# A modulated mixer and gated feed-forward block with RMS normalisations

A Trainium2 kernel in Tile, and a series of changes to it. Each change is traced through the code, then its result is given.

The kernel takes 2048 tokens of width 1024 as two batches of two 512-token blocks: modulation and RMS norm, a convolution and spatial-gate mixer, a gated feed-forward layer, and a final norm. Projections run on the tensor engine as three float32r matmuls over high and low halves, and the feed-forward matmuls use seven-product (Winograd-type) block sums whose right operands and down-projection weight sums are staged in the DRAM tiles `hd`, `gd` and `sd`. All PSUM tiles share tag `ps` with eight slots; SBUF work shares tags such as `t` (17 slots), `panel` (14), `w` (6), `raw` (4) and `x` (4). Generators such as `ffn_inputs` are advanced by `next` between products, so that their loads, sums and stores overlap the matmuls. Data dependencies are derived from the order of accesses in the code, and slots of a tag go to tiles in the order of their first writes.

## The inputs

The reference program's inputs, by name, type and shape:

~~~text
x: float32 [1, 2048, 1024]
c: float32 [1, 1024]
w_mod: float32 [1, 1024, 6144]
b_mod: float32 [1, 6144]
norm_mix: float32 [1, 1024]
w_in: float32 [1, 1024, 2560]
conv_w: float32 [1, 3, 512]
v_norm: float32 [1, 512]
w_s: float32 [1, 8, 128, 128]
b_s: float32 [1, 8, 128]
out_norm_a: float32 [1, 512]
out_norm_b: float32 [1, 512]
w_out: float32 [1, 1024, 1024]
norm_ffn: float32 [1, 1024]
w_up: float32 [1, 1024, 5632]
w_down: float32 [1, 2816, 1024]
norm_final: float32 [1024]
~~~

## The kernel

This version passes the check below.

~~~python
from contextlib import ExitStack, nullcontext
import concourse.bass as bass
import concourse.tile as tile
from concourse import mybir
from concourse.masks import make_identity
from concourse._compat import with_exitstack
F32 = mybir.dt.float32
F32R = mybir.dt.float32r
AF = mybir.ActivationFunctionType
ALU = mybir.AluOpType
P = 128
S = 2048
D = 1024
CW = 512
FF = 2816
HD = 64
NH = 8
Q = 512
NQ = S // Q
NB = 2
QB = NQ // NB
KT = D // P
CT = CW // P
NJ = FF // P
NPR = NJ // 2
EPS = 1e-6
HS = 0.375 ** 0.2
V_NMIX, V_NFFN, V_NFIN, V_ONA, V_ONB, V_CW, V_BMOD, V_BS = 0, 8, 16, 24, 28, 32, 44, 92
NVEC = 100
U_CONV, U_V, U_U, U_OUT, U_FF = 0, 12, 16, 20, 28
NU = U_FF + 3 * NJ
LEFT = {"P1": "A11", "P2": "A12", "P3": "S4", "P4": "A22", "P5": "S1", "P6": "S2", "P7": "S3"}
RIGHT = {"P1": "B11", "P2": "B21", "P3": "B22", "P4": "T4", "P5": "T1", "P6": "T2", "P7": "T3"}
RIGHTS = tuple(RIGHT.values())
@with_exitstack
def trunk_kernel(
    ctx: ExitStack,
    tc: tile.TileContext,
    xT: bass.AP,
    crow: bass.AP,
    wpair: bass.AP,
    wmodT: bass.AP,
    vecs: bass.AP,
    vnorm: bass.AP,
    wsT: bass.AP,
    wts: bass.AP,
    outT: bass.AP,
):
    nc = tc.nc
    const = ctx.enter_context(tc.tile_pool(name="const", bufs=1))
    pool = ctx.enter_context(tc.tile_pool(name="pool", bufs=1))
    psum = ctx.enter_context(tc.tile_pool(name="psum", bufs=8, space=bass.MemoryType.PSUM))
    gd = [{n: tc.dram_tile([P, NB, Q], F32, name=f"gd_{p}_{n}") for n in RIGHTS} for p in range(NPR)]
    sd = [tc.dram_tile([P, 4, 512], F32, name=f"sd_{p}") for p in range(NPR)]
    hd = [{n: tc.dram_tile([P, 4, Q], F32, name=f"hd_{b}_{n}") for n in RIGHTS} for b in range(NB)]
    xd = [[tc.dram_tile([P, 4, Q], F32, name=f"xd_{b}_{k}") for k in range(4)] for b in range(NB)]
    rd = [[tc.dram_tile([P, Q], F32, name=f"rd_{b}_{i}") for i in range(QB)] for b in range(NB)]
    def ps_tile(name):
        return psum.tile([P, Q], F32, tag="ps", name=name)
    def panel(name, shape, dt=F32R):
        return pool.tile(shape, dt, tag="panel", name=name, bufs=14)
    def xslot(name, shape, dt=F32):
        return pool.tile(shape, dt, tag="x", name=name, bufs=4)
    def wslot(name):
        return pool.tile([P, 2, 512], F32R, tag="w", name=name, bufs=6)
    def rawslot(name):
        return pool.tile([P, 1024], F32, tag="raw", name=name, bufs=4)
    def tmx(name):
        return pool.tile([P, Q + 2], F32, tag="t", name=name, bufs=17)
    def tmp(name):
        return tmx(name)[:, :Q]
    vec = const.tile([P, NVEC], F32, name="vec")
    ident = const.tile([P, P], F32, name="ident")
    ones_r = {n: const.tile([P, P], F32R, name=f"ones_{n}") for n in (D, CW)}
    for n, ones in ones_r.items():
        nc.vector.memset(ident, 1.0 / n)
        nc.vector.tensor_copy(ones, ident)
    ones_d = ones_r[D].bitcast(F32)
    eps_t = const.tile([P, 1], F32, name="eps_t")
    nc.vector.memset(eps_t, EPS * HS ** -2)
    make_identity(nc, ident)
    mod = const.tile([P, 48], F32, name="mod")
    gain = const.tile([P, 2, KT], F32, name="gain")
    halo = const.tile([P, CT, 2], F32, name="halo")
    nc.vector.memset(halo, 0.0)
    vn_b = const.tile([P, CW], F32, name="vn_b")
    def vcol(i):
        return vec[:, i:i + 1]
    def gcol(dt):
        return mod[:, 40 + dt:41 + dt]
    def rsqrt_into(r, ms, n):
        nc.scalar.activation(r, ms, AF.Abs_reciprocal_sqrt, bias=eps_t, scale=HS ** -2)
        y = tmp("y")[:, :n]
        a = tmp("a")[:, :n]
        nc.vector.tensor_mul(y, r, r)
        nc.vector.scalar_tensor_tensor(out=y, in0=ms, scalar=EPS, in1=y, op0=ALU.add, op1=ALU.mult)
        nc.vector.scalar_tensor_tensor(
            out=a, in0=y, scalar=-10.0 / 3.0 * HS ** 2, in1=y, op0=ALU.add, op1=ALU.mult
        )
        nc.vector.scalar_tensor_tensor(out=r, in0=a, scalar=5.0 * HS ** 4, in1=r, op0=ALU.add, op1=ALU.mult)
    def square_into(acc, src, first, add=None):
        if first:
            square = nc.scalar.activation(acc, src, AF.Square)
        else:
            sq = tmp("sq")[:, :src.shape[-1]]
            square = nc.scalar.activation(sq, src, AF.Square)
            (add or nc.vector).tensor_add(acc, acc, sq)
        return square.ins
    def rms_finish(ms, n, name):
        r = tmp(f"R_{name}")[:, :n]
        rsqrt_into(r, ms, n)
        return r
    def rms_sum(sums, name, add=None):
        total = sums[0]
        for t in sums[1:]:
            (add or nc.gpsimd).tensor_add(total, total, t)
        hi, lo = [pool.tile([P, Q + 2], F32R, tag="t", name=f"{k}_{name}", bufs=17)[:, :Q] for k in ("hi", "lo")]
        nc.scalar.copy(hi, total)
        nc.vector.tensor_sub(lo, total, hi.bitcast(F32))
        return hi, lo
    def rms_rows(halves, n, name):
        ms = ps_tile(f"ms_{name}")
        for k, h in enumerate(halves):
            nc.tensor.matmul(ms, ones_r[n], h, start=k == 0, stop=k == 1)
        return rms_finish(ms, Q, name)
    def split(dst, src, sub=None):
        nc.scalar.copy(dst[:, 0, :], src)
        (sub or nc.vector).tensor_sub(dst[:, 1, :], src, dst[:, 0, :].bitcast(F32))
    last = {}
    def load_raw(u, name):
        raw = rawslot(f"raw_{name}")
        last["load"] = nc.sync.dma_start(raw, wts[u]).ins
        return raw
    def halves(u, name, slot=None):
        raw = load_raw(u, name)
        out = []
        for k in range(2):
            w = (slot or wslot)(f"w_{name}_{k}")
            split(w, raw[:, k * 512:k * 512 + 512])
            out.append(w)
        return out
    def mm3(ps, l_hi, l_lo, r_hi, r_lo, start, stop, onto=False):
        nc.tensor.matmul(ps, l_hi, r_hi, start=start, stop=False, skip_group_check=onto)
        nc.tensor.matmul(ps, l_hi, r_lo, start=False, stop=False, skip_group_check=onto)
        nc.tensor.matmul(ps, l_lo, r_hi, start=False, stop=stop, skip_group_check=onto)
    def project(ps, ws, hq, kts=range(KT)):
        for kt in kts:
            w = ws[kt // 4]
            ksl = slice(kt % 4 * P, kt % 4 * P + P)
            mm3(ps, w[:, 0, ksl], w[:, 1, ksl], hq[kt][:, 0, :], hq[kt][:, 1, :], kt == 0, kt == KT - 1)
    cw = xslot("cw", [P, 2, D])
    cb = cw[:, 0, :]
    def add_bias(t):
        nc.vector.tensor_add(mod[:, t:t + 1], mod[:, t:t + 1], vcol(V_BMOD + t))
    def modulation(t, w):
        nc.vector.scalar_tensor_tensor(
            out=w, in0=w, scalar=1.0, in1=cb, op0=ALU.mult, op1=ALU.mult, accum_out=mod[:, t:t + 1]
        )
        add_bias(t)
    def gains(i, g0, kt):
        nc.vector.scalar_tensor_tensor(
            out=gain[:, i, kt:kt + 1], in0=mod[:, 24 * i + 8 + kt:24 * i + 9 + kt], scalar=1.0,
            in1=vcol(g0 + kt), op0=ALU.add, op1=ALU.mult,
        )
    todo = list(range(16, 48))
    def more_modulation(n):
        for _ in range(min(n, len(todo))):
            t = todo.pop(0)
            raw = rawslot(f"wm_{t}")
            nc.sync.dma_start(raw, wmodT[t - 16])
            modulation(t, raw)
            if 32 <= t < 40:
                gains(1, V_NFFN, t - 32)
    def scaled(dst, src, r, i, kt):
        nc.vector.scalar_tensor_tensor(
            out=dst, in0=src, scalar=gain[:, i, kt:kt + 1], in1=r, op0=ALU.mult, op1=ALU.mult
        )
    def shifted(h, u, i, kt):
        sh = mod[:, 24 * i + kt:24 * i + kt + 1]
        nc.scalar.activation(h[:, 0, :], u, AF.Identity, bias=sh)
        nc.vector.scalar_tensor_tensor(
            out=h[:, 1, :], in0=u, scalar=sh, in1=h[:, 0, :].bitcast(F32), op0=ALU.add, op1=ALU.subtract
        )
    def load_x(q):
        xs = []
        for kt in range(KT):
            xt = tmx(f"xin_{q}_{kt}")[:, :Q]
            nc.sync.dma_start(xt, xT[q, :, kt, :])
            xs.append(xt)
        return xs
    def x_squares(q, xs, add=None):
        acc = tmp(f"acc_sx_{q}")
        for kt in range(KT):
            square_into(acc, xs[kt], kt == 0, add)
        return acc
    def hi_lo_views(name, n):
        out = []
        for k in range(n // 2):
            t = panel(f"{name}_{k}", [P, 2, 2, Q])
            out += [t[:, 0], t[:, 1]]
        return out
    class Inputs:
        def __init__(self, q):
            self.q, self.h, self.t = q, [], None
        def add(self, src, r, kt, busy=False):
            if kt % 2 == 0:
                self.t = panel(f"h_{self.q}_{kt}", [P, 2, 2, Q])
            h = self.t[:, kt % 2]
            if busy:
                nc.gpsimd.tensor_mul(src, src, r)
                nc.scalar.activation(src, src, AF.Identity, bias=mod[:, kt:kt + 1], scale=gain[:, 0, kt:kt + 1])
                split(h, src)
            else:
                u = tmp(f"u_{self.q}_{kt}")
                scaled(u, src, r, 0, kt)
                shifted(h, u, 0, kt)
            self.h.append(h)
            return h
    class Conv:
        def __init__(self, b):
            self.b = b
            self.ya = None
            self.begun = set()
        def gate(self, ct, i, cg, hc, bg):
            b = self.b
            if self.ya is None:
                self.ya = [xslot(f"ya_{b}_{k}", [P, 4, Q]) for k in range(QB)]
                self.acc = [tmp(f"acc_sa_{b}_{k}") for k in range(QB)]
            cgs = tmp(f"cg_{b}_{ct}_{i}")
            nc.scalar.copy(cgs, cg)
            z = tmx(f"z_{b}_{ct}_{i}")
            nc.vector.tensor_copy(z[:, 0:2], halo[:, ct, :])
            nc.vector.tensor_mul(z[:, 2:], hc, cgs)
            nc.vector.tensor_copy(halo[:, ct, :], z[:, Q:Q + 2])
            t = tmp(f"cv_{b}_{ct}_{i}")
            nc.scalar.mul(t, z[:, 0:Q], vcol(V_CW + ct))
            for k in (1, 2):
                nc.vector.scalar_tensor_tensor(
                    out=t, in0=z[:, k:k + Q], scalar=vcol(V_CW + 4 * k + ct), in1=t,
                    op0=ALU.mult, op1=ALU.add,
                )
            y = self.ya[i][:, ct, :]
            nc.vector.tensor_mul(y, bg, t)
            square_into(self.acc[i], y, i not in self.begun)
            self.begun.add(i)
        def total(self):
            self.sums = [rms_sum([acc], f"a{self.b}_{i}") for i, acc in enumerate(self.acc)]
        def normalise(self, i):
            r = rms_rows(self.sums[i], CW, f"a{self.b}_{i}")
            for ct in range(CT):
                nc.vector.tensor_mul(self.ya[i][:, ct, :], self.ya[i][:, ct, :], r)
        def split(self, i):
            views = hi_lo_views(f"ya_{self.b}_{i}", CT)
            for ct in range(CT):
                scaled_split(views[ct], self.ya[i][:, ct, :], vcol(V_ONA + ct))
            return views
    def scaled_split(h, src, col):
        nc.scalar.mul(h[:, 0, :], src, col)
        nc.vector.scalar_tensor_tensor(
            out=h[:, 1, :], in0=src, scalar=col, in1=h[:, 0, :].bitcast(F32), op0=ALU.mult, op1=ALU.subtract
        )
    def token_rms(t, name):
        n = Q // P
        ms = pool.tile([P, n], F32, tag="ms", name=f"ms_{name}", bufs=1)
        for c in range(n):
            sq = tmp(f"sq_{name}")
            nc.scalar.activation(sq, t[:, c, :], AF.Square, accum_out=ms[:, c:c + 1])
        nc.vector.tensor_scalar_mul(ms, ms, 1.0 / CW)
        r = pool.tile([P, n], F32, tag="rt", name=f"rt_{name}", bufs=2)
        rsqrt_into(r, ms, n)
        return r
    def token_major(u0, hqs, outs, name, after=lambda kt: None):
        pss = [[ps_tile(f"{name}_{i}_{c}") for c in range(Q // P)] for i in range(len(hqs))]
        for kt in range(KT):
            if kt % 2 == 0:
                ws = halves(u0 + kt // 2, f"{name}_{kt // 2}")
            w = ws[kt % 2]
            for i, hq in enumerate(hqs):
                for c in range(Q // P):
                    csl = slice(c * P, c * P + P)
                    mm3(pss[i][c], hq[kt][:, 0, csl], hq[kt][:, 1, csl], w[:, 0, :], w[:, 1, :],
                        kt == 0, kt == KT - 1)
            after(kt)
        for i, out in enumerate(outs):
            for c in range(Q // P):
                nc.scalar.activation(out[:, c, :], pss[i][c], AF.Gelu_apprx_tanh)
    def spatial_gate(u, vn, ws_sb, name):
        for hp in range(NH // 2):
            ps = ps_tile(f"mx_{name}_{hp}").rearrange("p (h c d) -> p h c d", h=2, d=HD)
            for k in range(2):
                h = 2 * hp + k
                dsl = slice(h * HD, h * HD + HD)
                nc.tensor.matmul(ps[:, k], ws_sb[:, h * P:h * P + P], vn[:, :, dsl], start=True, stop=True)
            for k in range(2):
                h = 2 * hp + k
                dsl = slice(h * HD, h * HD + HD)
                nc.vector.scalar_tensor_tensor(
                    out=u[:, :, dsl], in0=ps[:, k], scalar=vcol(V_BS + h), in1=u[:, :, dsl],
                    op0=ALU.add, op1=ALU.mult,
                )
        r = token_rms(u, f"y_{name}")
        for c in range(Q // P):
            nc.vector.tensor_scalar_mul(u[:, c, :], u[:, c, :], r[:, c:c + 1])
    def channel_major(y, name):
        out = hi_lo_views(f"yb_{name}", CT)
        for ct in range(CT):
            ps = ps_tile(f"tr_{name}_{ct}")
            for c in range(Q // P):
                csl = slice(c * P, c * P + P)
                nc.tensor.transpose(ps[:, csl], y[:, c, ct * P:ct * P + P], ident)
            scaled_split(out[ct], ps, vcol(V_ONB + ct))
        return out
    def spatial_weights(dst):
        nc.sync.dma_start(dst.rearrange("p (h i) -> p h i", h=NH), wsT)
        nc.gpsimd.affine_select(
            out=dst.rearrange("p (h i) -> p h i", h=NH), in_=dst.rearrange("p (h i) -> p h i", h=NH),
            compare_op=ALU.is_ge, fill=0.0, base=0, pattern=[[0, NH], [1, P]], channel_multiplier=-1,
        )
    def mixer(b, hT, conv, ws_sb, step):
        vn = [panel(f"v_{b}_{i}", [P, 4, Q], F32) for i in range(QB)]
        conv.total()
        token_major(U_V, hT, vn, f"v{b}", lambda kt: (more_modulation(2), step()))
        for i in range(QB):
            conv.normalise(i)
        for i, v in enumerate(vn):
            r = token_rms(v, f"v{b}_{i}")
            for c in range(Q // P):
                nc.vector.scalar_tensor_tensor(
                    out=v[:, c, :], in0=v[:, c, :], scalar=r[:, c:c + 1], in1=vn_b, op0=ALU.mult, op1=ALU.mult
                )
        us = [panel(f"u_{b}_{i}", [P, 4, Q], F32) for i in range(QB)]
        y = []
        token_major(U_U, hT[:1], us[:1], f"u{b}_0", lambda kt: (more_modulation(1), step()))
        spatial_gate(us[0], vn[0], ws_sb, f"{b}_0")
        y.append(conv.split(0))
        def after(kt):
            step()
            if kt == 5:
                y[0] += channel_major(us[0], f"{b}_0")
        token_major(U_U, hT[1:], us[1:], f"u{b}_1", after)
        spatial_gate(us[1], vn[1], ws_sb, f"{b}_1")
        y.append(conv.split(1))
        return y, lambda: channel_major(us[1], f"{b}_1")
    def out_proj(b, y, late, step):
        xt = [xslot(f"x1_{b}_{k}", [P, 2, 2, Q]) for k in range(4)]
        for k in range(4):
            for d in range(2):
                nc.sync.dma_start(xt[k][:, d], xT[QB * b:QB * b + QB, :, 2 * k + d, :].rearrange("q p c -> p q c"))
        x1 = [xt[dt // 2][:, dt % 2] for dt in range(KT)]
        for i in range(QB):
            acc = tmp(f"s1_{b}_{i}")
            for dt in range(KT):
                ws = halves(U_OUT + dt, f"o{b}_{i}_{dt}")
                ps = ps_tile(f"o{b}_{i}_{dt}")
                project(ps, ws, y[i])
                x = x1[dt][:, i]
                nc.vector.scalar_tensor_tensor(
                    out=x, in0=ps, scalar=mod[:, 16 + dt:17 + dt], in1=x, op0=ALU.mult, op1=ALU.add
                )
                nc.sync.dma_start(xd[b][dt // 2][:, 2 * (dt % 2) + i, :], x)
                if dt < KT - 1:
                    square_into(acc, x, dt == 0)
                else:
                    sq = tmp("sq")
                    nc.scalar.activation(sq, x, AF.Square)
                if (i, dt) == (0, 1):
                    y[1] += late()
                step()
            late_rms.append((b, i, rms_sum([acc, sq], f"1{b}_{i}")))
    late_rms = []
    def finish_rms():
        for b, i, sums in late_rms:
            r = rms_rows(sums, D, f"1{b}_{i}")
            nc.sync.dma_start(rd[b][i], r)
        late_rms.clear()
    class Late:
        def __init__(self):
            self.stores = []
        def put(self, dst, t):
            self.stores.append((dst, t))
        def flush(self):
            with tc.issue_after(last["load"]):
                for dst, t in self.stores:
                    nc.sync.dma_start(dst, t)
            self.stores = []
    def ffn_inputs(b):
        late = Late()
        def put(name, kt, t):
            late.put(hd[b][name][:, kt, :], t)
        def get(i, kt):
            t = tmp(f"b_{b}_{i}_{kt}")
            nc.sync.dma_start(t, xd[b][kt // 2][:, 2 * (kt % 2) + i, :])
            return t
        def scale(i, t):
            nc.gpsimd.tensor_mul(t, t, rs[i])
        def shift(kt, t):
            nc.scalar.activation(
                t, t, AF.Identity, bias=mod[:, 24 + kt:25 + kt], scale=gain[:, 1, kt:kt + 1]
            )
        rs = [tmp(f"r_{b}_{i}") for i in range(QB)]
        for i in range(QB):
            nc.sync.dma_start(rs[i], rd[b][i])
        yield
        for kt in range(4):
            late.flush()
            b11, t1 = get(0, kt), get(1, kt)
            yield
            scale(0, b11)
            scale(1, t1)
            yield
            shift(kt, b11)
            shift(kt, t1)
            put("B11", kt, b11)
            t2 = get(1, kt + 4)
            yield
            late.flush()
            nc.gpsimd.tensor_sub(t1, t1, b11)
            put("T1", kt, t1)
            scale(1, t2)
            yield
            late.flush()
            shift(kt + 4, t2)
            put("B22", kt, t2)
            b21 = get(0, kt + 4)
            yield
            late.flush()
            scale(0, b21)
            yield
            shift(kt + 4, b21)
            put("B21", kt, b21)
            nc.gpsimd.tensor_sub(t2, t2, t1)
            put("T2", kt, t2)
            yield
            late.flush()
            nc.gpsimd.tensor_sub(b11, t2, b11)
            put("T3", kt, b11)
            yield
            late.flush()
            nc.gpsimd.tensor_sub(b21, b21, t2)
            put("T4", kt, b21)
            yield
        late.flush()
    def down_sums():
        late = Late()
        def get(p, name):
            t = tmp(f"{name}_d{p}")
            u = U_FF + 3 * (2 * p + int(name[2]) - 1) + 2
            nc.sync.dma_start(t, wts[u][:, 512 * (int(name[1]) - 1):][:, :512])
            return t
        def put(p, name, t):
            late.put(sd[p][:, ("S2", "S1", "S4", "S3").index(name), :], t)
        for p in range(NPR):
            a21, a22, a11 = [get(p, n) for n in ("A21", "A22", "A11")]
            nc.gpsimd.tensor_add(a21, a21, a22)
            put(p, "S1", a21)
            nc.gpsimd.tensor_sub(a11, a21, a11)
            put(p, "S2", a11)
            yield
            late.flush()
            nc.gpsimd.tensor_sub(a22, a22, a11)
            put(p, "S3", a22)
            a12 = get(p, "A12")
            nc.gpsimd.tensor_sub(a12, a12, a11)
            put(p, "S4", a12)
            yield
            late.flush()
    ORDER_UP = ("P1", "P5", "P6", "P2", "P7", "P3", "P4")
    BACKGROUND_0, BACKGROUND_1 = (1, 2, 4, 5), (2, 5)
    ORDER_DOWN = ("P1", "P6", "P7", "P4", "P5", "P3", "P2")
    class Panel:
        def __init__(self, b):
            self.b, self.t = b, {}
        def load(self, name):
            self.raw = []
            for kt in range(4):
                raw = tmp(f"raw_{name}_{self.b}_{kt}")
                nc.sync.dma_start(raw, hd[self.b][name][:, kt, :])
                self.raw.append(raw)
        def split(self, name):
            self.t[name] = hi_lo_views(f"{name}_{self.b}", 4)
            for kt in range(4):
                split(self.t[name][kt], self.raw[kt])
        def steps(self):
            for p in ORDER_UP:
                self.load(RIGHT[p])
                yield
                self.split(RIGHT[p])
                yield
    class Up:
        def __init__(self, b, j, t):
            self.b, self.j, self.t = b, j, t
            self.w, self.ps = {}, {}
            self.rg, self.ru = [load_raw(U_FF + 3 * j + k, f"gu{b}_{j}_{k}") for k in range(2)]
            self.sx = {}
        def put(self, name, src):
            if name[0] == "A":
                self.w[name] = wslot(f"{name}_{self.b}_{self.j}")
            else:
                k = "S1S2S3S4".index(name) // 4
                if k not in self.sx:
                    self.sx[k] = xslot(f"ws_{self.b}_{self.j}_{k}", [P, 2, 2, 512], F32R)
                self.w[name] = self.sx[k][:, int(name[1]) % 2]
            split(self.w[name], src)
        def weights(self, p):
            a11, a12, a21, a22 = self.rg[:, :512], self.rg[:, 512:], self.ru[:, :512], self.ru[:, 512:]
            if p == "P1":
                self.put("A11", a11)
                nc.gpsimd.tensor_add(a21, a21, a22)
                nc.gpsimd.tensor_sub(a11, a21, a11)
            elif p == "P5":
                self.put("S1", a21)
                nc.gpsimd.tensor_sub(a21, a22, a11)
            elif p == "P6":
                self.put("S2", a11)
            elif p == "P2":
                self.put("A12", a12)
                nc.gpsimd.tensor_sub(a12, a12, a11)
            elif p == "P7":
                self.put("S3", a21)
            elif p == "P3":
                self.put("S4", a12)
            else:
                self.put("A22", a22)
        def product(self, p):
            n = f"{self.b}_{self.j}"
            bank = {"P5": "d", "P3": "d", "P2": "e"}.get(p, "a")
            first = p in ("P1", "P5", "P2")
            if first:
                self.ps[bank] = ps_tile(f"gu{n}_{bank}")
            ps = self.ps[bank]
            w, t = self.w[LEFT[p]], self.t[RIGHT[p]]
            for kt in range(4):
                ksl = slice(kt * P, kt * P + P)
                mm3(ps, w[:, 0, ksl], w[:, 1, ksl], t[kt][:, 0, :], t[kt][:, 1, :],
                    first and kt == 0, kt == 3, not first)
            return getattr(self, "after_" + p)()
        def copy(self, name, bank):
            t = tmp(f"{name}_{self.b}_{self.j}")
            return t, nc.scalar.copy(t, self.ps[bank]).ins
        def after_P1(self):
            self.s, ins = self.copy("s", "a")
            return ins
        def after_P5(self):
            self.c22, ins = self.copy("c22", "d")
            return ins
        def after_P6(self):
            self.u, ins = self.copy("u", "a")
            return ins
        def after_P2(self):
            nc.vector.tensor_add(self.s, self.ps["e"], self.s)
            return nc.scalar.activation(self.s, self.s, AF.Silu).ins
        def after_P7(self):
            return nc.vector.tensor_add(self.c22, self.ps["a"], self.c22).ins
        def after_P3(self):
            nc.vector.tensor_add(self.u, self.ps["d"], self.u)
            nc.scalar.activation(self.u, self.u, AF.Silu)
            return nc.vector.tensor_mul(self.c22, self.c22, self.u).ins
        def after_P4(self):
            return nc.vector.tensor_mul(self.s, self.ps["a"], self.s).ins
    class Pair:
        def __init__(self, b, p, t):
            self.b, self.p = b, p
            self.us = [Up(b, 2 * p + k, t) for k in range(2)]
        def weights(self, prod):
            for u in self.us:
                u.weights(prod)
        def product(self, prod):
            for u in self.us:
                ins = u.product(prod)
            return ins
        def put(self, name, g):
            nc.sync.dma_start(gd[self.p][name][:, self.b, :], g)
        def sums(self):
            (b11, t1), (b21, b22) = [(u.s, u.c22) for u in self.us]
            nc.gpsimd.tensor_sub(t1, t1, b11)
            self.t2 = tmp(f"t2_{self.b}_{self.p}")
            nc.gpsimd.tensor_sub(self.t2, b22, t1)
        def stores(self):
            (b11, t1), (b21, b22) = [(u.s, u.c22) for u in self.us]
            for name, g in (("B11", b11), ("B21", b21), ("B22", b22), ("T1", t1), ("T2", self.t2)):
                self.put(name, g)
            nc.gpsimd.tensor_sub(b11, self.t2, b11)
            nc.gpsimd.tensor_sub(b21, b21, self.t2)
        def last_stores(self):
            self.put("T3", self.us[0].s)
            self.put("T4", self.us[1].s)
    def ups(panels, begin, backgrounds):
        todo = [(b, p) for b in range(NB) for p in range(NPR)]
        pair, before = begin, None
        for n, (b, p) in enumerate(todo):
            after = Pair(*todo[n + 1], panels[todo[n + 1][0]].t) if n + 1 < len(todo) else None
            bg = backgrounds[b]
            due = pair.due
            for k, prod in enumerate(ORDER_UP):
                ins = pair.product(prod)
                with tc.issue_after(ins):
                    if k == 0 and due:
                        pair.weights(due)
                    if k and after:
                        after.weights(ORDER_UP[k - 1])
                if p == NPR - 1 and b + 1 < NB:
                    if k:
                        panels[b + 1].split(RIGHT[ORDER_UP[k - 1]])
                    panels[b + 1].load(RIGHT[prod])
                elif p == 0 and b and k == 0:
                    panels[b].split(RIGHT[ORDER_UP[-1]])
                if before:
                    if k == 0:
                        before.sums()
                    if k == 3:
                        with tc.issue_after(last["load"]):
                            before.stores()
                    if k == 5:
                        with tc.issue_after(last["load"]):
                            before.last_stores()
                if k in (BACKGROUND_0, BACKGROUND_1)[b]:
                    next(bg, None)
            if after:
                after.due = ORDER_UP[-1]
            if p == NPR - 1:
                for _ in bg:
                    pass
            before, pair = pair, after
        return before
    def down(last_pair):
        x, ps = [[] for _ in range(NB)], {}
        fs = [Finish(b, x[b]) for b in range(NB)]
        def left(prod, p):
            w = wslot(f"{LEFT[prod]}_d{p}")
            name = LEFT[prod]
            if name[0] == "A":
                src = wts[U_FF + 3 * (2 * p + int(name[2]) - 1) + 2][:, 512 * (int(name[1]) - 1):][:, :512]
            else:
                src = sd[p][:, ("S2", "S1", "S4", "S3").index(name), :]
            raw = tmp(f"raw_{name}_d{p}")
            last["load"] = nc.sync.dma_start(raw, src).ins
            split(w, raw)
            return w
        def right(prod, p):
            t = panel(f"{RIGHT[prod]}_d{p}", [P, 2, NB * Q])
            raw = rawslot(f"raw_{RIGHT[prod]}_d{p}")
            nc.sync.dma_start(raw, gd[p][RIGHT[prod]].rearrange("p b q -> p (b q)"))
            split(t, raw)
            return [t[:, :, b * Q:b * Q + Q] for b in range(NB)]
        def products(prod, p, b, w, t, first, ss=range(4)):
            for s in ss:
                ssl = slice(s * P, s * P + P)
                mm3(ps[b, s], w[:, 0, ssl], w[:, 1, ssl], t[:, 0, :], t[:, 1, :],
                    first and p == 0, p == NPR - 1, not first)
        def update(b, s, hi, i):
            dt = s + 4 * hi
            nc.vector.scalar_tensor_tensor(
                out=x[b][dt][:, i], in0=ps[b, s], scalar=gcol(dt), in1=x[b][dt][:, i], op0=ALU.mult, op1=ALU.add
            )
        lands = {"P1": (0, 0), "P6": (0, 1), "P7": (1, 1), "P4": (1, 0), "P5": (1, 1), "P3": (0, 1)}
        early = {("P1", p): (left("P1", p), right("P1", p)) for p in range(3)}
        last_pair.sums()
        last_pair.stores()
        last_pair.last_stores()
        for prod in ORDER_DOWN[:-1]:
            first = prod in ("P1", "P5")
            if first:
                for b in range(NB):
                    for s in range(4):
                        ps[b, s] = ps_tile(f"d_{prod}_{b}_{s}")
            for p in range(NPR):
                w, t = early.pop((prod, p), None) or (left(prod, p), right(prod, p))
                for b in range(NB):
                    products(prod, p, b, w, t[b], first)
                if prod == "P1" and 2 <= p < 10:
                    b, k = (p - 2) % 2, (p - 2) // 2
                    xt = (panel if b else xslot)(f"x2_{b}_{k}", [P, 2, 2, Q], F32)
                    with tc.issue_after(last["load"]):
                        nc.sync.dma_start(xt.rearrange("p a q c -> p (a q) c"), xd[b][k])
                    x[b] += [xt[:, 0], xt[:, 1]]
                if p in (3, 7) and prod in ("P5", "P3"):
                    fs[p // 4].squares(int(prod == "P3"), range(4, KT))
            for b in range(NB):
                for s in range(4):
                    update(b, s, *lands[prod])
        lag = 6
        rights, lefts = {}, {}
        for n in range(NPR + lag):
            while len(rights) < min(n + 3, NPR):
                rights[len(rights)] = right("P2", len(rights))
            for b in range(NB):
                p = n - b * lag
                for k in range(5 if n == NPR + 1 else 3):
                    if 0 <= p + k < NPR and (b, p + k) not in lefts:
                        lefts[b, p + k] = left("P2", p + k)
                if p == 0:
                    for s in range(4):
                        ps[b, s] = ps_tile(f"d_P2_{b}_{s}")
                if 0 <= p < NPR - 3 * b:
                    products("P2", p, b, lefts[b, p], rights[p][b], True)
            if n == 0:
                for f in fs:
                    f.squares(1, range(4))
                    f.add_up(1)
            if n in (2, 4):
                fs[n // 2 - 1].normalise(1)
            if n == NPR - 1:
                for s in range(4):
                    update(0, s, 0, 0)
                    fs[0].square(0, s)
                fs[0].add_up(0, nc.vector)
            if n == NPR + 1:
                fs[0].normalise(0, spare=True)
        for s in range(4):
            for p in range(NPR - 3, NPR):
                products("P2", p, 1, lefts[1, p], rights[p][1], True, [s])
            update(1, s, 0, 0)
            fs[1].square(0, s)
            if s < 3:
                nc.vector.tensor_add(fs[1].sums[0][0], fs[1].sums[0][0], fs[1].sums[0][s + 1])
        ms = ps_tile("ms_last")
        nc.tensor.matmul(ms, ones_d, fs[1].sums[0][0], start=True, stop=False)
        nc.tensor.matmul(ms, ones_d, fs[1].sums[0][4], start=False, stop=True)
        fs[1].normalise(0, rms_finish(ms, Q, "last"))
    class Finish:
        def __init__(self, b, x):
            self.b, self.x, self.sums, self.total = b, x, {}, {}
        def add_up(self, i, add=None):
            self.total[i] = rms_sum(self.sums[i], f"f{self.b}_{i}", add)
        def square(self, i, dt):
            sq = tmp("sq")
            nc.scalar.activation(sq, self.x[dt][:, i], AF.Square)
            self.sums.setdefault(i, []).append(sq)
        def squares(self, i, dts=range(KT)):
            acc = tmp(f"sf_{self.b}_{i}")
            for dt in dts:
                square_into(acc, self.x[dt][:, i], dt == dts[0], nc.gpsimd)
            self.sums.setdefault(i, []).append(acc)
        def normalise(self, i, r=None, spare=False):
            if r is None:
                r = rms_rows(self.total[i], D, f"f{self.b}_{i}")
            for dt in range(KT):
                xi = self.x[dt][:, i]
                if spare:
                    nc.scalar.mul(xi, xi, vcol(V_NFIN + dt))
                    nc.gpsimd.tensor_mul(xi, xi, r)
                else:
                    nc.vector.scalar_tensor_tensor(
                        out=xi, in0=xi, scalar=vcol(V_NFIN + dt), in1=r, op0=ALU.mult, op1=ALU.mult
                    )
                nc.sync.dma_start(outT[QB * self.b + i, :, dt, :], xi)
    def start():
        n = 8
        nc.scalar.activation(mod[:, 0:1], eps_t, AF.Silu)
        c_sb = rawslot("c_sb")[:1, :]
        nc.sync.dma_start(c_sb, crow)
        xs = load_x(0)
        nc.sync.dma_start(vec, vecs)
        cps = [ps_tile(f"c_{k}") for k in range(2)]
        for k in range(2):
            nc.tensor.matmul(cps[k], ones_d[:1, :], c_sb[:, k * Q:k * Q + Q], start=True, stop=True)
        ms = ps_tile("ms_x0")
        conv = Conv(0)
        pss = [ps_tile(f"c0_{u}_0") for u in range(n)]
        acc = tmp("sx_0")
        for kt in range(KT):
            square = square_into(acc, xs[kt], kt == 0)
            if kt in (3, 5):
                k = (kt - 3) // 2
                with tc.issue_after(square):
                    nc.scalar.activation(cb[:, k * Q:k * Q + Q], cps[k], AF.Silu, scale=float(D))
        nc.tensor.matmul(ms, ones_d, acc, start=True, stop=True)
        h0 = Inputs(0)
        for kt in range(KT):
            pair = xslot(f"wp_{kt}", [P, 2, D])
            nc.sync.dma_start(pair, wpair[kt])
            raw = rawslot(f"raw_c0_k{kt}")
            nc.sync.dma_start(
                raw.rearrange("p (u c) -> p u c", u=n),
                wts[U_CONV:U_CONV + n, :, kt * P:kt * P + P].rearrange("u p c -> p u c"),
            )
            if kt == 0:
                nc.gpsimd.tensor_mul(pair[:, 0, :], pair[:, 0, :], cb)
                nc.scalar.activation(pair[:, 0, :], pair[:, 0, :], AF.Copy, accum_out=mod[:, 0:1])
            else:
                with tc.issue_after(head) if kt == 1 else nullcontext():
                    modulation(kt, pair[:, 0, :])
            with tc.issue_after(head) if kt == 1 else nullcontext():
                modulation(8 + kt, pair[:, 1, :])
            gains(0, V_NMIX, kt)
            w = panel(f"c0_k{kt}", [P, 2, 1024])
            split(w, raw, nc.gpsimd)
            if kt == 0:
                r = rms_finish(ms, Q, "x0")
                with tc.issue_after(nc.cur_bb.bb.instructions[-1]):
                    add_bias(0)
            h = h0.add(xs[kt], r, kt)
            head = nc.cur_bb.bb.instructions[-1]
            for u in range(n):
                sl = slice(u * P, u * P + P)
                mm3(pss[u], w[:, 0, sl], w[:, 1, sl], h[:, 0, :], h[:, 1, :], kt == 0, kt == KT - 1)
        xs = []
        for k in range(2):
            half = panel(f"x_1_{k}", [P, 4, Q], F32)
            nc.sync.dma_start(half, xT[1, :, 4 * k:4 * k + 4, :])
            xs += [half[:, t, :] for t in range(4)]
        total = rms_sum([x_squares(1, xs)], "x1")
        row = {(u, 0): ps for u, ps in enumerate(pss)}
        def unit(u, i, h, ws=None):
            ws = ws or halves(U_CONV + u, f"c0_{u}_{i}")
            row[u, i] = ps_tile(f"c0_{u}_{i}")
            project(row[u, i], ws, h)
        def gate(ct, i):
            conv.gate(ct, i, *[row[3 * ct + k, i] for k in range(3)])
        gate(0, 0)
        gate(1, 0)
        unit(8, 0, h0.h)
        r = rms_rows(total, D, "x1")
        h1 = Inputs(1)
        for kt in range(KT):
            h1.add(xs[kt], r, kt)
        gate(2, 0)
        spatial_weights(cw[:, 1, :])
        nc.sync.dma_start(vn_b, vnorm.partition_broadcast(P))
        for u in (9, 10, 11):
            unit(u, 0, h0.h)
        gate(3, 0)
        for u in (9, 10, 11, 8, 6, 7, 0, 1, 2, 3, 4, 5):
            unit(u, 1, h1.h)
            more_modulation(1)
            if u in (11, 7, 2, 5):
                gate(u // 3, 1)
        return [h0.h, h1.h], conv, cw[:, 1, :]
    def prepare(b, hT):
        for i in range(QB):
            q = QB * b + i
            with tc.issue_after(last["load"]):
                xs = load_x(q)
            yield
            h = Inputs(q)
            hT.append(h.h)
            acc = tmp(f"sx_{q}")
            for kt in range(KT):
                square_into(acc, xs[kt], kt == 0, nc.gpsimd)
                yield
            total = rms_sum([acc], f"x{q}")
            for _ in range(4):
                yield
            r = rms_rows(total, D, f"x{q}")
            for kt in range(KT):
                h.add(xs[kt], r, kt, True)
                yield
    def restart(b, hT, step):
        conv = Conv(b)
        ws_sb = xslot(f"ws_{b}", [P, D])
        spatial_weights(ws_sb)
        for ct in range(CT):
            ws = [halves(U_CONV + 3 * ct + k, f"c{b}_{ct}_{k}") for k in range(3)]
            for i in range(QB):
                row = []
                for k in range(3):
                    ps = ps_tile(f"c{b}_{3 * ct + k}_{i}")
                    project(ps, ws[k], hT[i])
                    row.append(ps)
                conv.gate(ct, i, *row)
                step()
            if ct == 0:
                finish_rms()
        return hT, conv, ws_sb
    def stepper(g, n=1):
        return lambda: [next(g, None) for _ in range(n)]
    hT, conv, ws_sb = start()
    h0, hT = hT, []
    def later():
        for _ in range(14):
            yield
        yield from prepare(1, hT)
    g = later()
    y, late = mixer(0, h0, conv, ws_sb, stepper(g))
    out_proj(0, y, late, stepper(g, 2))
    for _ in g:
        pass
    g = ffn_inputs(0)
    step = stepper(g)
    restart_step = lambda: None if late_rms else step()
    hT, conv, ws_sb = restart(1, hT, restart_step)
    y, late = mixer(1, hT, conv, ws_sb, stepper(g, 2))
    for _ in g:
        pass
    panels = [Panel(b) for b in range(NB)]
    def begin():
        yield from panels[0].steps()
    g = begin()
    out_proj(1, y, late, stepper(g))
    for _ in g:
        pass
    first = Pair(0, 0, panels[0].t)
    for prod in ORDER_UP:
        first.weights(prod)
    first.due = None
    def inputs():
        finish_rms()
        yield from ffn_inputs(1)
    down(ups(panels, first, [inputs(), down_sums()]))
def _columns(a):
    return a.reshape(-1, P).T
def _k_tiles(w):
    return w.reshape(-1, P, w.shape[1]).transpose(1, 0, 2)
def _layouts(x, c, w_mod, b_mod, norm_mix, w_in, conv_w, v_norm, w_s, b_s,
             out_norm_a, out_norm_b, w_out, norm_ffn, w_up, w_down, norm_final):
    import numpy as np
    units = []
    for ct in range(CT):
        for k in (1, 2, 0):
            o = k * CW + ct * P
            units.append(_k_tiles(w_in[0][:, o:o + P]))
    for o in (2048, 1536):
        for k in range(4):
            units.append(_k_tiles(w_in[0][2 * k * P:(2 * k + 2) * P, o:o + CW]))
    for dt in range(KT):
        units.append(_k_tiles(w_out[0][:, dt * P:dt * P + P]))
    for j in range(NJ):
        units.append(_k_tiles(w_up[0][:, j * P:j * P + P]))
        units.append(_k_tiles(w_up[0][:, FF + j * P:FF + j * P + P]))
        units.append(w_down[0][j * P:j * P + P])
    pairs = w_mod[0].T.reshape(6, KT, P, D)[:2].transpose(1, 2, 0, 3)
    vecs = np.concatenate(
        [_columns(norm_mix[0]), _columns(norm_ffn[0]), _columns(norm_final), _columns(out_norm_a[0]),
         _columns(out_norm_b[0]), _columns(conv_w[0].reshape(-1)), _columns(b_mod[0]), b_s[0].T], axis=1)
    return {
        "xT": x[0].T.reshape(KT, P, NQ, Q).transpose(2, 1, 0, 3),
        "crow": c[0],
        "wpair": pairs,
        "wmodT": w_mod[0].T.reshape(48, P, D)[16:],
        "vecs": vecs,
        "vnorm": v_norm[0],
        "wsT": w_s[0].transpose(2, 0, 1),
        "wts": np.stack([u.reshape(P, 1024) for u in units]),
    }
def kernel(**inputs):
    import numpy as np
    import concourse.bacc as bacc
    from concourse.bass_utils import run_bass_kernel_spmd
    nc = bacc.Bacc("TRN2", target_bir_lowering=False, num_devices=1, dynamic_dma_scratch_size=1024)
    arrays, args = {}, []
    for name, a in _layouts(**{k: np.asarray(v) for k, v in inputs.items()}).items():
        a = np.ascontiguousarray(a)
        arrays[f"in_{name}"] = a
        args.append(nc.dram_tensor(f"in_{name}", a.shape, mybir.dt.from_np(a.dtype), kind="ExternalInput").ap())
    out = nc.dram_tensor("outT", (NQ, P, KT, Q), F32, kind="ExternalOutput").ap()
    with tile.TileContext(nc) as tc:
        trunk_kernel(tc, *args, out)
    r = run_bass_kernel_spmd(nc, [arrays], core_ids=[0])
    got = r.results[0]["outT"]
    return np.ascontiguousarray(got.transpose(0, 3, 2, 1)).reshape(1, S, D)
~~~

## The check

Each version is built for the chip and then run in the instruction-level simulator with its race detector on. The run must end, and the outputs must be finite and agree with the reference within bounds. A version can fail by a data race (a PSUM bank conflict among them), a semaphore race, a deadlock, NaN or inf, wrong values, a read of memory that it has not written, or a refusal by the build. The simulator fills memory that was never written with NaN and refuses most reads of bytes that still belong to an earlier tile. Tile gives a tile its slot at its first write; tiles of one tag take their slots in the order in which the code first writes them, while other ready work may be reordered; a deadlock over slots is found when the kernel is built.

## Change 1, to the kernel above

~~~diff
--- before.py
+++ after.py
@@ -693,12 +693,12 @@
                         ps[b, s] = ps_tile(f"d_P2_{b}_{s}")
                 if 0 <= p < NPR - 3 * b:
                     products("P2", p, b, lefts[b, p], rights[p][b], True)
-            if n == 0:
-                for f in fs:
-                    f.squares(1, range(4))
-                    f.add_up(1)
-            if n in (2, 4):
-                fs[n // 2 - 1].normalise(1)
+            if n in (1, 2):
+                fs[n - 1].squares(1, range(4), (nc.gpsimd, nc.vector)[n - 1])
+            if n in (2, 3):
+                fs[n - 2].add_up(1, (nc.gpsimd, nc.vector)[n - 2])
+            if n in (4, 5):
+                fs[n - 4].normalise(1)
             if n == NPR - 1:
                 for s in range(4):
                     update(0, s, 0, 0)
@@ -711,11 +711,11 @@
                 products("P2", p, 1, lefts[1, p], rights[p][1], True, [s])
             update(1, s, 0, 0)
             fs[1].square(0, s)
-            if s < 3:
-                nc.vector.tensor_add(fs[1].sums[0][0], fs[1].sums[0][0], fs[1].sums[0][s + 1])
+            if s in (1, 2):
+                nc.vector.tensor_add(fs[1].sums[0][0], fs[1].sums[0][0], fs[1].sums[0][s])
         ms = ps_tile("ms_last")
-        nc.tensor.matmul(ms, ones_d, fs[1].sums[0][0], start=True, stop=False)
-        nc.tensor.matmul(ms, ones_d, fs[1].sums[0][4], start=False, stop=True)
+        for k in (0, 3, 4):
+            nc.tensor.matmul(ms, ones_d, fs[1].sums[0][k], start=k == 0, stop=k == 4)
         fs[1].normalise(0, rms_finish(ms, Q, "last"))
     class Finish:
         def __init__(self, b, x):
@@ -726,10 +726,10 @@
             sq = tmp("sq")
             nc.scalar.activation(sq, self.x[dt][:, i], AF.Square)
             self.sums.setdefault(i, []).append(sq)
-        def squares(self, i, dts=range(KT)):
+        def squares(self, i, dts=range(KT), add=None):
             acc = tmp(f"sf_{self.b}_{i}")
             for dt in dts:
-                square_into(acc, self.x[dt][:, i], dt == dts[0], nc.gpsimd)
+                square_into(acc, self.x[dt][:, i], dt == dts[0], add or nc.gpsimd)
             self.sums.setdefault(i, []).append(acc)
         def normalise(self, i, r=None, spare=False):
             if r is None:
@@ -778,9 +778,9 @@
                 nc.gpsimd.tensor_mul(pair[:, 0, :], pair[:, 0, :], cb)
                 nc.scalar.activation(pair[:, 0, :], pair[:, 0, :], AF.Copy, accum_out=mod[:, 0:1])
             else:
-                with tc.issue_after(head) if kt == 1 else nullcontext():
+                with tc.issue_after(head):
                     modulation(kt, pair[:, 0, :])
-            with tc.issue_after(head) if kt == 1 else nullcontext():
+            with tc.issue_after(head) if kt else nullcontext():
                 modulation(8 + kt, pair[:, 1, :])
             gains(0, V_NMIX, kt)
             w = panel(f"c0_k{kt}", [P, 2, 1024])
@@ -812,13 +812,16 @@
         unit(8, 0, h0.h)
         r = rms_rows(total, D, "x1")
         h1 = Inputs(1)
-        for kt in range(KT):
-            h1.add(xs[kt], r, kt)
-        gate(2, 0)
-        spatial_weights(cw[:, 1, :])
-        nc.sync.dma_start(vn_b, vnorm.partition_broadcast(P))
-        for u in (9, 10, 11):
-            unit(u, 0, h0.h)
+        for u in (9, 10, 11, None):
+            for _ in range(2):
+                kt = len(h1.h)
+                h1.add(xs[kt], r, kt)
+            if u:
+                unit(u, 0, h0.h)
+            if u == 9:
+                gate(2, 0)
+                spatial_weights(cw[:, 1, :])
+                nc.sync.dma_start(vn_b, vnorm.partition_broadcast(P))
         gate(3, 0)
         for u in (9, 10, 11, 8, 6, 7, 0, 1, 2, 3, 4, 5):
             unit(u, 1, h1.h)
@@ -894,6 +897,8 @@
         first.weights(prod)
     first.due = None
     def inputs():
+        for _ in range(2):
+            yield
         finish_rms()
         yield from ffn_inputs(1)
     down(ups(panels, first, [inputs(), down_sums()]))
~~~

This change spreads the P2-phase `squares`, `add_up` and `normalise` over other iterations and engines, regroups the last sum, orders `start`'s modulation after `head`, interleaves `h1.add` with `unit`, and delays `inputs` two steps. Two things are to be checked: whether every `hd[1]` store is flushed before `panels[1].load` reads it, and whether each `ms_f` tile gets a `ps` slot before `d_P2_1` claims its four.

For batch 0, `ups` calls `next(bg, None)` at `k` = 1, 2, 4 and 5, so pairs `p` = 0 to 9 make 40 calls. `ffn_inputs` yields once before its loop and nine times for each of four `kt`, which is 37; the two new yields make 39. Call 40 runs the final `late.flush()`, at `k` = 5 of `p` = 9. The first `panels[b + 1].load(RIGHT[prod])` stands at `k` = 0 of `p` = 10, so all 28 stores precede every load in the code, and each load depends on the stores to its own tile.

At `n` = 4 and 5 the four `d_P2_0` tiles hold half of the eight `ps` slots, and the two `ms_f` tiles make six. `d_P2_1` asks for four at `n` = 6: two are free, and two follow once `rms_finish` has read each `ms`. Those reads need `hi` and `lo`, made at `n` = 2 and 3, and `t` slots for the tiles of `rms_finish`. The two `i` = 0 accumulators and the two `hi`/`lo` pairs leave eleven of the 17 `t` slots for these and for the `raw` tiles of `left`, so nothing waits backwards.

The last sum folds entries 1 and 2 into entry 0, and matmuls over 0, 3 and 4 cover all five. In `start`, `head` belongs to the preceding `kt`, so its edges point forward, and all eight `h1.add` calls still precede the first `unit(u, 1, h1.h)`.

Verdict: it passes the check.

Result: the version passed the check.

## Change 2, to the kernel above

~~~diff
--- before.py
+++ after.py
@@ -681,11 +681,11 @@
         lag = 6
         rights, lefts = {}, {}
         for n in range(NPR + lag):
-            while len(rights) < min(n + 3, NPR):
+            while len(rights) < min(n + (4 if n < 4 else 3), NPR):
                 rights[len(rights)] = right("P2", len(rights))
             for b in range(NB):
                 p = n - b * lag
-                for k in range(5 if n == NPR + 1 else 3):
+                for k in range(5 if n == NPR + 1 or n < 4 else 3):
                     if 0 <= p + k < NPR and (b, p + k) not in lefts:
                         lefts[b, p + k] = left("P2", p + k)
                 if p == 0:
@@ -693,12 +693,12 @@
                         ps[b, s] = ps_tile(f"d_P2_{b}_{s}")
                 if 0 <= p < NPR - 3 * b:
                     products("P2", p, b, lefts[b, p], rights[p][b], True)
-            if n == 0:
-                for f in fs:
-                    f.squares(1, range(4))
-                    f.add_up(1)
             if n in (2, 4):
-                fs[n // 2 - 1].normalise(1)
+                fs[n // 2 - 1].squares(1, range(4))
+            if n in (3, 5):
+                fs[n // 2 - 1].add_up(1)
+            if n in (6, 8):
+                fs[n // 2 - 3].normalise(1)
             if n == NPR - 1:
                 for s in range(4):
                     update(0, s, 0, 0)
@@ -726,10 +726,10 @@
             sq = tmp("sq")
             nc.scalar.activation(sq, self.x[dt][:, i], AF.Square)
             self.sums.setdefault(i, []).append(sq)
-        def squares(self, i, dts=range(KT)):
+        def squares(self, i, dts=range(KT), add=None):
             acc = tmp(f"sf_{self.b}_{i}")
             for dt in dts:
-                square_into(acc, self.x[dt][:, i], dt == dts[0], nc.gpsimd)
+                square_into(acc, self.x[dt][:, i], dt == dts[0], add or nc.gpsimd)
             self.sums.setdefault(i, []).append(acc)
         def normalise(self, i, r=None, spare=False):
             if r is None:
@@ -894,6 +894,8 @@
         first.weights(prod)
     first.due = None
     def inputs():
+        for _ in range(2):
+            yield
         finish_rms()
         yield from ffn_inputs(1)
     down(ups(panels, first, [inputs(), down_sums()]))
~~~

This change prefetches more P2 panels and weights in early iterations, moves the `squares`, `add_up` and `normalise` of `i=1` to later ones, and delays `inputs` by two steps. Two things are to be checked: whether the `ms_f` tiles at `n` 6 and 8 can get `ps` slots without waiting on work queued behind them, and whether every `hd[1]` store precedes its `panels[1].load`.

The four `d_P2_0` tiles take `ps` slots at `n` = 0 and keep them until `update(0, s, 0, 0)` at `n == NPR - 1`, which is 10. At `n` = 6, `p` is 0 for `b` = 1, and `products` writes the four `d_P2_1` tiles, which stay until the final updates. `fs[0].normalise(1)` comes after them in that iteration, so its `ms` tile is a ninth on eight slots. A slot is freed only when `b` = 0 has finished `p` = 10. Even with the wider prefetch, `lefts[0, 8]` is made at `n` = 6 and `lefts[0, 9]` at `n` = 7. The `raw` of `left` has tag `t`, and its first write must follow that of the `R_` tile in `rms_finish`, which reads `ms`. So `ms` waits for `update`, `update` for `lefts[0, 9]`, that load for `R_`, and `R_` for `ms`.

`inputs` now yields 2 + 37 = 39 times, and pairs 0 to 9 make 40 `next` calls, so the last flush precedes the first `load` at `p` = 10. The stores are in order, but the `ps` circle cannot open.

Verdict: it deadlocks.

Result: the version deadlocked.

~~~text
DeadlockException: Deadlock detected!
Tile ms_f0_1_14377 (needed by I-14378, InstMatmult from kernel.py::124) is waiting for a slot of tag 'ps' of pool 'psum' (bufs=8); all of that tag's slots are held by d_P2_0_0_14181, d_P2_0_1_14182, d_P2_0_2_14183, d_P2_0_3_14184, d_P2_1_0_14361, d_P2_1_1_14362, d_P2_1_2_14363, d_P2_1_3_14364.
If the tiles on a line above must be live at the same time, raise bufs= for their tag or give some of them another tag.
  line 948, in kernel: with tile.TileContext(nc) as tc:
~~~

## Change 3, to the kernel above

~~~diff
--- before.py
+++ after.py
@@ -685,7 +685,7 @@
                 rights[len(rights)] = right("P2", len(rights))
             for b in range(NB):
                 p = n - b * lag
-                for k in range(5 if n == NPR + 1 else 3):
+                for k in range(5 if n == NPR + 1 or n < 4 else 3):
                     if 0 <= p + k < NPR and (b, p + k) not in lefts:
                         lefts[b, p + k] = left("P2", p + k)
                 if p == 0:
@@ -693,12 +693,12 @@
                         ps[b, s] = ps_tile(f"d_P2_{b}_{s}")
                 if 0 <= p < NPR - 3 * b:
                     products("P2", p, b, lefts[b, p], rights[p][b], True)
-            if n == 0:
-                for f in fs:
-                    f.squares(1, range(4))
-                    f.add_up(1)
             if n in (2, 4):
-                fs[n // 2 - 1].normalise(1)
+                fs[n // 2 - 1].squares(1, range(4))
+            if n in (3, 5):
+                fs[n // 2 - 1].add_up(1)
+            if n in (6, 8):
+                fs[n // 2 - 3].normalise(1)
             if n == NPR - 1:
                 for s in range(4):
                     update(0, s, 0, 0)
@@ -894,6 +894,8 @@
         first.weights(prod)
     first.due = None
     def inputs():
+        for _ in range(2):
+            yield
         finish_rms()
         yield from ffn_inputs(1)
     down(ups(panels, first, [inputs(), down_sums()]))
~~~

This change prefetches more `left("P2", ...)` weights while `n < 4`, moves the `squares`, `add_up` and `normalise` of `i=1` to later iterations, and delays `inputs` by two steps. Two things are to be checked: whether the six `w` slots admit the extra `lefts` of both `b` without a circular wait, and whether `ms_f` at `n` 6 and 8 can get a `ps` slot beside both `d_P2` groups.

The `w` tiles are requested in this order: `lefts[0, 0]` to `[0, 4]` at `n` = 0, `[0, 5]` at 1, `[0, 6]` and `[1, 0]` at 2, `[0, 7]` and `[1, 1]` at 3, `[0, 8]` and `[1, 2]` at 6. The seventh to the twelfth each take the slot of a `b` = 0 tile whose `products` stand earlier: `[1, 1]` takes that of `[0, 3]`, used just before it at `n` = 3. Six slots suffice with no circle.

In `ps`, `d_P2_0` holds four slots from `n` = 0 until `update(0, s, 0, 0)` at `n` = 10. `d_P2_1` takes the other four at `n` = 6, before `fs[0].normalise(1)` in that iteration asks for `ms`. That `update` needs the products of `p` = 9 and 10, and `lefts[0, 9]` is made at `n` = 7. Its `raw` has tag `t` and is first written after the `R_` tile of `rms_finish`, whose first write reads `ms`. `ms` waits for `update`, `update` for `lefts[0, 9]`, that for `R_`, and `R_` for `ms`: the circle is closed.

Verdict: it deadlocks.

Result: the version deadlocked.

~~~text
DeadlockException: Deadlock detected!
Tile ms_f0_1_14377 (needed by I-14378, InstMatmult from kernel.py::124) is waiting for a slot of tag 'ps' of pool 'psum' (bufs=8); all of that tag's slots are held by d_P2_0_0_14176, d_P2_0_1_14177, d_P2_0_2_14178, d_P2_0_3_14179, d_P2_1_0_14361, d_P2_1_1_14362, d_P2_1_2_14363, d_P2_1_3_14364.
If the tiles on a line above must be live at the same time, raise bufs= for their tag or give some of them another tag.
  line 948, in kernel: with tile.TileContext(nc) as tc:
~~~

## Change 4, on top of change 1

~~~diff
--- before.py
+++ after.py
@@ -681,7 +681,7 @@
         lag = 6
         rights, lefts = {}, {}
         for n in range(NPR + lag):
-            while len(rights) < min(n + 3, NPR):
+            while len(rights) < min(n + (4 if n < 4 else 3), NPR):
                 rights[len(rights)] = right("P2", len(rights))
             for b in range(NB):
                 p = n - b * lag
~~~

This change makes the P2 loop of `down` request `right("P2", ...)` one panel further ahead while `n < 4`. Two things are to be checked: whether the 14 `panel` slots hold the live `rights` beside the four `x2_1` tiles until `b=1` has used them, and whether the four `raw` slots, in their new order of first writes, are freed without a circular wait.

Of the 14 `panel` slots, four hold the `x2_1` tiles, which leaves ten for `rights`. The new bound requests 4, 5, 6 and 7 panels by `n` = 0, 1, 2 and 3; `n` = 4 adds none, and from `n` = 5 the count is `n + 3` again. Nine are requested by `n` = 6 and the tenth at `n` = 7. `rights[10]`, at `n` = 8, is the only one that must wait for another of the `rights`. It takes that of `rights[0]`, last read by `b` = 1 at `n` = 6. That product needs `lefts[1, 0]` and `d_P2_1`, neither of which depends on `rights[10]`, so the slots suffice.

In the P2 loop only `right` takes `raw` slots, because `left` loads into tag `t`. The eleven `raw` tiles keep their order among themselves and only move earlier against other tags. Each is freed by its `split`, one scalar copy and one vector subtraction, which need the panel's own slot and no `ps` or `t` slot. With four `raw` slots, a fifth load waits for an earlier split and for nothing behind it.

Verdict: it passes the check.

Result: the version passed the check.

## Change 5, on top of change 1

~~~diff
--- before.py
+++ after.py
@@ -693,12 +693,12 @@
                         ps[b, s] = ps_tile(f"d_P2_{b}_{s}")
                 if 0 <= p < NPR - 3 * b:
                     products("P2", p, b, lefts[b, p], rights[p][b], True)
-            if n in (1, 2):
-                fs[n - 1].squares(1, range(4), (nc.gpsimd, nc.vector)[n - 1])
-            if n in (2, 3):
-                fs[n - 2].add_up(1, (nc.gpsimd, nc.vector)[n - 2])
-            if n in (4, 5):
-                fs[n - 4].normalise(1)
+            if n in (2, 4):
+                fs[n // 2 - 1].squares(1, range(4))
+            if n in (3, 5):
+                fs[n // 2 - 1].add_up(1)
+            if n in (6, 8):
+                fs[n // 2 - 3].normalise(1)
             if n == NPR - 1:
                 for s in range(4):
                     update(0, s, 0, 0)
@@ -726,10 +726,10 @@
             sq = tmp("sq")
             nc.scalar.activation(sq, self.x[dt][:, i], AF.Square)
             self.sums.setdefault(i, []).append(sq)
-        def squares(self, i, dts=range(KT), add=None):
+        def squares(self, i, dts=range(KT)):
             acc = tmp(f"sf_{self.b}_{i}")
             for dt in dts:
-                square_into(acc, self.x[dt][:, i], dt == dts[0], add or nc.gpsimd)
+                square_into(acc, self.x[dt][:, i], dt == dts[0], nc.gpsimd)
             self.sums.setdefault(i, []).append(acc)
         def normalise(self, i, r=None, spare=False):
             if r is None:
~~~

This change moves the P2-phase `squares`, `add_up` and `normalise` of `i=1` to later iterations, returns their additions to `nc.gpsimd`, and drops the `add` argument of `squares`. Two things are to be checked: whether the `hi` and `lo` tiles kept until `normalise` leave enough `t` slots for the `left` loads, and whether `ms_f` gets a `ps` slot once `d_P2_0` and `d_P2_1` are both live.

At `n` = 6 the long-lived `t` tiles are the two `i` = 0 accumulators of the `Finish` objects and two `hi`/`lo` pairs, made at `n` = 3 and 5. That is six of 17. The eleven left serve the `raw` tiles of `left`, each freed by its `split`, and the three tiles of `rms_finish`. The count is enough.

`d_P2_0` owns four `ps` slots from `n` = 0 to `update(0, s, 0, 0)` at `n` = 10. At `n` = 6, `p` is 0 for `b` = 1; `products` writes `d_P2_1` into the other four, and `fs[0].normalise(1)` then needs a ninth slot for `ms`. `d_P2_1` is read out only after the loop, so `d_P2_0` must go first. It needs products of `p` = 9, and `lefts[0, 9]` is made at `n` = 7. The `raw` of that load has tag `t` and follows the `R_` tile, whose first write reads `ms`. Thus `ms` waits for `update`, `update` for `lefts[0, 9]`, its `raw` for `R_`, and `R_` for `ms`. No member of this circle can move.

Verdict: it deadlocks.

Result: the version deadlocked.

~~~text
DeadlockException: Deadlock detected!
Tile ms_f0_1_14377 (needed by I-14378, InstMatmult from kernel.py::124) is waiting for a slot of tag 'ps' of pool 'psum' (bufs=8); all of that tag's slots are held by d_P2_0_0_14166, d_P2_0_1_14167, d_P2_0_2_14168, d_P2_0_3_14169, d_P2_1_0_14361, d_P2_1_1_14362, d_P2_1_2_14363, d_P2_1_3_14364.
If the tiles on a line above must be live at the same time, raise bufs= for their tag or give some of them another tag.
  line 951, in kernel: with tile.TileContext(nc) as tc:
~~~
